# A change to a kernel

A Trainium2 kernel in Tile. Each change is traced through the code before it is run; then its result is given, and at the end why.

## The inputs

From the reference program:

~~~python
D_MODEL = 2048
BATCH = 1
SEQ = 256
DEPTH = 2
N_MEM = 256
N_MIXERS = 2
N_DIFF_LAYERS = (DEPTH + 1) // 2
N_MLA_LAYERS = DEPTH // 2
ROPE_THETA = 500000.0
Q_BLOCK = 128
EPS = 1e-6
DA_HEAD_DIM = 128
DA_HEADS = D_MODEL // (2 * DA_HEAD_DIM)
DA_ROT = DA_HEAD_DIM // 4
MLA_NOPE = 128
MLA_ROPE = 64
MLA_V = 128
MLA_HEADS = D_MODEL // MLA_V
MLA_Q_LORA = D_MODEL // 4
MLA_KV_LORA = D_MODEL // 4
CA_HEADS = 4
CA_HEAD_DIM = 128
D_FF = 4 * D_MODEL
kernel_name = "hybrid_diffattn_mla_memxattn_sqrelu"
_drawn_inputs = setup_inputs
def setup_inputs(seed: int = 0) -> dict:
    key = jax.random.key(seed)
    ks = jax.random.split(key, 22)
    D = D_MODEL
    return {
        "x": _normal(ks[0], (BATCH, SEQ, D), 1.0),
        "mem": _normal(ks[1], (BATCH, N_MEM, D), 1.0),
        "positions": jnp.broadcast_to(jnp.arange(SEQ, dtype=jnp.int32), (BATCH, SEQ)),
        "attn_norm": _gain(ks[2], (DEPTH, D)),
        "cross_norm": _gain(ks[3], (DEPTH, D)),
        "mlp_norm": _gain(ks[4], (DEPTH, D)),
        "mem_norm": _gain(ks[5], (D,)),
        "final_norm": _gain(ks[6], (D,)),
        "da_wqkv": _normal(ks[7], (N_DIFF_LAYERS, D, 3 * D), D ** -0.5),
        "da_lambda": _normal(ks[8], (N_DIFF_LAYERS, 4, DA_HEAD_DIM), 0.1),
        "da_subln": _gain(ks[9], (N_DIFF_LAYERS, 2 * DA_HEAD_DIM)),
        "da_wo": _normal(ks[10], (N_DIFF_LAYERS, D, D), D ** -0.5),
        "mla_wdown": _normal(ks[11], (N_MLA_LAYERS, D, MLA_Q_LORA + MLA_KV_LORA + MLA_ROPE), D ** -0.5),
        "mla_q_norm": _gain(ks[12], (N_MLA_LAYERS, MLA_Q_LORA)),
        "mla_kv_norm": _gain(ks[13], (N_MLA_LAYERS, MLA_KV_LORA)),
        "mla_wuq": _normal(ks[14], (N_MLA_LAYERS, MLA_Q_LORA, MLA_HEADS * (MLA_NOPE + MLA_ROPE)), MLA_Q_LORA ** -0.5),
        "mla_wukv": _normal(ks[15], (N_MLA_LAYERS, MLA_KV_LORA, MLA_HEADS * (MLA_NOPE + MLA_V)), MLA_KV_LORA ** -0.5),
        "mla_wo": _normal(ks[16], (N_MLA_LAYERS, MLA_HEADS * MLA_V, D), (MLA_HEADS * MLA_V) ** -0.5),
        "ca_wq": _normal(ks[17], (DEPTH, D, CA_HEADS * CA_HEAD_DIM), D ** -0.5),
        "ca_wkv": _normal(ks[18], (DEPTH, D, 2 * CA_HEADS * CA_HEAD_DIM), D ** -0.5),
        "ca_wo": _normal(ks[19], (DEPTH, CA_HEADS * CA_HEAD_DIM, D), (CA_HEADS * CA_HEAD_DIM) ** -0.5),
        "mlp_wup": _normal(ks[20], (DEPTH, D, D_FF), D ** -0.5),
        "mlp_wdown": _normal(ks[21], (DEPTH, D_FF, D), D_FF ** -0.5),
    }
def setup_inputs(seed=0):
    import zlib
    import numpy as np
    out = dict(_drawn_inputs(seed))
    spreads = {}
    factors = {'cross_norm': 8.0,
     'mlp_norm': 2.703,
     'mem_norm': 8.0,
     'final_norm': 2.789,
     'da_subln': 3.83,
     'mla_q_norm': 8.0,
     'mla_kv_norm': 8.0}
    for name, (base, spread) in spreads.items():
        noise = np.random.default_rng([zlib.crc32(name.encode()), seed]).standard_normal(out[name].shape)
        drawn = base * np.exp(spread * noise) if base else spread * noise
        out[name] = __import__('jax').numpy.asarray(drawn.astype(out[name].dtype))
    for name, factor in factors.items():
        out[name] = (out[name] * factor).astype(out[name].dtype)
    return out
~~~

## The kernel

This version passes the check below. Parts that the changes do not touch are left out, as marked.

~~~python
import math
from contextlib import ExitStack
import numpy as np
import concourse.bass as bass
import concourse.tile as tile
from concourse import mybir
from concourse._compat import with_exitstack
F32 = mybir.dt.float32
F32R = mybir.dt.float32r
I32 = mybir.dt.int32
AF = mybir.ActivationFunctionType
ALU = mybir.AluOpType
AX = mybir.AxisListType
P = 128
D = 2048
S = 256
NT = 2
CH = 512
# ... lines 19 to 23 left out
EVS = 7
# ... lines 25 to 35 left out
def trunk(ctx, tc, x, xT, mem, memT, positions, gcols, gfinal, lam_vecs, consts, W, out):
    nc = tc.nc
    def pool(name, bufs, space=None):
        kw = {"space": space} if space else {}
        return ctx.enter_context(tc.tile_pool(name=name, bufs=bufs, **kw))
    keep = pool("keep", 1)
    wraw = pool("wraw", RAWS)
    whalf = pool("whalf", 4)
    units = pool("units", 12)
    work = pool("work", 2)
# ... lines 46 to 48 left out
    def nm(s):
        serial[0] += 1
        return f"{s}_{serial[0]}"
    def unit():
        return units.tile([P, 2, 4, S], F32R, tag="unit", name=nm("unit"))
    def bank(tag="ax"):
        return banks.tile([P, CH], F32, tag="bank", name=nm(tag))
# ... lines 56 to 77 left out
                self.waits = None
                self.ready = clock[0] + d
        def due(self):
            if self.waits is not None:
                if not self.waits.done:
                    return math.inf
                self.waits = None
                self.ready = clock[0]
            return self.ready
    def pump():
        while True:
            now = [t for t in side if t.due() <= clock[0]]
            if not now:
                return
            min(now, key=lambda t: (t.ready, t.serial)).step()
    def need(tasks):
        for task in tasks:
            while not task.done:
                nxt = min(side, key=lambda t: (t.due(), t.serial))
                clock[0] = max(clock[0], nxt.due())
                nxt.step()
    class Held:
        def __init__(self, tile):
            self.tile = tile
            self.tasks = []
        def run(self, gen):
            self.tasks.append(Task(gen))
            return self
        def get(self, half, kk, t):
            return self.tile[:, half, kk, t * P : (t + 1) * P]
        def __getitem__(self, i):
            return self.tile[i]
    def side_bank():
        while not free_banks[0]:
            yield 0.5
        free_banks[0] -= 1
        return bank()
    def give_back():
        free_banks[0] += 1
    def mmul(o, stationary, moving, start, stop, alone=True):
        n = 1
        for d in moving.shape[1:]:
            n *= d
        clock[0] += max(0.11, n / 2400 + 0.0133)
        return nc.tensor.matmul(o, stationary, moving, start=start, stop=stop, skip_group_check=not alone)
    def flip(o, src):
        clock[0] += 0.109
        nc.tensor.transpose(o, src, ident)
    def f32(ap):
        return ap.bitcast(F32)
    def load(dst, src, queue=None):
        tc.keep_in_program_order((queue or nc.sync).dma_start(dst, src))
# ... lines 130 to 135 stand in the diff
        raw = raw_tile()
        n = 4 * width
        m = n // loads
        for i in range(loads):
            load(raw[:, i * m : (i + 1) * m], src[:, i * m : (i + 1) * m], queue)
        return halves_of(raw, n, pieces)
    class split_pieces:
# ... lines 143 to 148 stand in the diff
            if at == 0:
# ... lines 150 to 156 stand in the diff
        split = split_pieces(raw, n, pieces)
        for _ in range(pieces):
            split.next()
        return split.halves
    plan = []
    ready = []
    begun = []
    AHEAD = 4
    def fill():
        while len(ready) < AHEAD and plan:
            job = plan.pop(0)
            if callable(job) and job not in begun:
                job.begin()
            if plan and callable(plan[0]):
                begun.append(plan[0])
                plan[0].begin()
            if callable(job):
                ready.append(job())
            else:
                name, i, width = job
                ready.append(split_weights(W[name][i, :, : 4 * width], width))
    taken = [0]
    hooks = {}
    def take():
        fill()
        got = ready.pop(0)
        fill()
        taken[0] += 1
        if taken[0] in hooks:
            for hook in hooks[taken[0]]:
                hook()
        return got
    def unit_part(o, a, h, hi, lo, t, first, last):
        width = o.shape[-1]
        for k in range(2):
            kk = 2 * h + k
            ah, al = a.get(0, kk, t), a.get(1, kk, t)
            wh = hi[:, k * width : (k + 1) * width]
            wl = lo[:, k * width : (k + 1) * width]
            mmul(o, ah, wh, first and kk == 0, False)
            mmul(o, ah, wl, False, False)
            mmul(o, al, wh, False, last and kk == 3)
        pump()
    def matmul_chunk(acts, width=CH, turns=False):
        ps = [bank("mm") for _ in range(NT)]
        n = len(acts)
        def part(u, h, hi, lo, t):
            unit_part(ps[t][:, :width], acts[u], h, hi, lo, t, u == 0, u == n - 1)
        def ready_unit(u):
            need(acts[u].tasks)
        for u in range(n - 2 if turns else n):
            for h, (hi, lo) in enumerate(take()):
                ready_unit(u)
                for t in range(NT):
                    part(u, h, hi, lo, t)
        if turns:
# ... lines 213 to 215 left out
            for t in range(NT):
                for p in parts:
                    part(*p, t)
        return ps
    def chunk_T(acts, dst):
        ps = [bank("mm") for _ in range(2)]
# ... lines 222 to 229 left out
                        at = slice(k * CH + i * P, k * CH + (i + 1) * P)
                        ah, al = acts[u][:, 0, kk, :], acts[u][:, 1, kk, :]
                        first = u == 0 and kk == 0 and i % 2 == 0
                        last = u == n - 1 and kk == 3 and i % 2 == 1
                        mmul(o, hi[:, at], ah, first, False, False)
                        mmul(o, hi[:, at], al, False, False, False)
                        mmul(o, lo[:, at], ah, False, last, False)
                pump()
        def task():
            for p in range(2):
                pair_T(dst, p, ps[p])
            yield T_TURN
        dst.run(task())
    def pair_T(dst, p, ps):
        hi = dst[:, 0, 2 * p : 2 * p + 2, :]
        src = ps.rearrange("p (h q) -> p h q", h=2)
        nc.scalar.copy(hi, src)
        nc.vector.tensor_tensor(dst[:, 1, 2 * p : 2 * p + 2, :], src, f32(hi), ALU.subtract)
    def mm3(o, sh, sl, mh, ml, start, stop):
        mmul(o, sh, mh, start, False)
        mmul(o, sh, ml, False, False)
        mmul(o, sl, mh, False, stop)
    const = work.tile([P, NC_], F32, tag="ev", name="const", padded_shape=[P, CH], bufs=EVS)
    g = keep.tile([P, NG], F32, name="g")
    pos = keep.tile([P, NT], I32, name="pos")
    lamv = work.tile([P, 4, P], F32, tag="ev", name="lamv", bufs=EVS)
    xs = [keep.tile([P, D], F32, name=f"x{t}") for t in range(NT)]
    identr = keep.tile([P, P], F32R, name="identr")
    ident = f32(identr)
    maskr = keep.tile([P, P], F32R, name="maskr")
    mhalf = keep.tile([P, 1], F32, name="mhalf")
    nc.vector.memset(mhalf, -0.5)
    def split(dst, t, src):
        n = src.shape[1]
        hi = dst[:, 0, :n, t * P : (t + 1) * P]
        nc.scalar.copy(hi, src)
        nc.vector.tensor_tensor(dst[:, 1, :n, t * P : (t + 1) * P], src, f32(hi), ALU.subtract)
    def scaled(src, cols):
        tmp = work.tile([P, 4, P], F32, tag="ev", name=nm("xg"), bufs=EVS)
        nc.vector.tensor_tensor(tmp, src, cols.unsqueeze(2).broadcast_to([P, 4, P]), ALU.mult)
        return tmp
    def transpose4(src, pt):
        for k in range(4):
            flip(pt[:, k * P : (k + 1) * P], src[:, k * P : (k + 1) * P])
        return pt.rearrange("p (k t) -> p k t", k=4)
    def given_unit(src, u, gcol, pieces=None):
        dst = Held(unit())
        rows = raw_tile().rearrange("p (k t) -> p k t", t=S)
        for k, n in ((0, 1), (1, 1), (2, 2)) if pieces else ((0, 2), (2, 2)):
            load(rows[:, k : k + n], src[:, 4 * u + k : 4 * u + k + n, :])
            if pieces and k == 0:
                load(g, gcols)
            for i in range(k, k + n):
# ... lines 283 to 293 stand in the diff
        nc.vector.tensor_scalar(r[:, :n], ss, 1.0 / count, EPS, ALU.mult, ALU.add)
        nc.gpsimd.tensor_tensor(r[:, :n], r[:, :n], mhalf.broadcast_to([P, n]), ALU.pow)
        return r
    def row_norm(ss, count):
        tot = small.tile([P, 1], F32, tag="tot", name=nm("tot"))
        nc.vector.tensor_reduce(tot, ss, AX.X, ALU.add)
        return rsqrt_mean(tot, 1, count)
    def times(r, c, keep_name):
        o = small.tile([P, 1], F32, tag="times", name=nm(keep_name))
        nc.vector.tensor_scalar(o, r, c, None, ALU.mult)
        return o
    class Stream:
        def __init__(self, gcol):
            self.gcol = gcol
            self.units = {}
            self.ss = [small.tile([P, 4], F32, tag="ss", name=nm("ss"), bufs=6) for _ in range(NT)]
        def feed(self, c, t, ps):
            if c not in self.units:
                self.units[c] = Held(unit())
            xc = xs[t][:, c * CH : (c + 1) * CH]
            def task():
                sum_squares(self.ss[t][:, c : c + 1], xc)
                yield T_ADD
                pt = transpose4(xc, ps)
                split(self.units[c], t, scaled(pt, g[:, self.gcol + 4 * c : self.gcol + 4 * c + 4]))
                yield T_TURN
            self.units[c].run(task())
        def done(self):
            self.rstd = [row_norm(self.ss[t], D)[:, 0:1] for t in range(NT)]
            return [self.units[c] for c in range(4)]
    class Forms(Stream):
        def __init__(self, gcol):
            super().__init__(gcol)
            self.raw = [raw_tile().rearrange("p (k t) -> p k t", t=P) for _ in range(NT)]
            self.forms = {}
        def form(self, key):
            if key not in self.forms:
                self.forms[key] = Held(unit().rearrange("p a k (h t) -> p a (k h) t", t=P))
            return self.forms[key]
        def pieces(self, key):
            f = self.form(key)
            return f.tasks, lambda half, kk: f[:, half, kk]
        def halves(self, key, x, src):
            f = self.form(key)
            hi = f[:, 0, 4 * x : 4 * x + 4]
            nc.scalar.copy(hi, src)
            nc.vector.tensor_tensor(f[:, 1, 4 * x : 4 * x + 4], src, f32(hi), ALU.subtract)
        def feed(self, c, t, ps):
            xc = xs[t][:, c * CH : (c + 1) * CH]
            def task():
                sum_squares(self.ss[t][:, c : c + 1], xc)
                yield T_ADD
                pt = transpose4(xc, ps)
                rows = self.raw[t][:, 4 * c : 4 * c + 4]
                cols = g[:, self.gcol + 4 * c : self.gcol + 4 * c + 4]
                nc.vector.tensor_tensor(rows, pt, cols.unsqueeze(2).broadcast_to([P, 4, P]), ALU.mult)
# ... lines 350 to 352 left out
        def sums(self):
# ... lines 354 to 356 left out
            for x in range(2):
                views = [self.raw[t][:, 8 * h + 4 * x : 8 * h + 4 * x + 4] for t in range(NT) for h in range(2)]
# ... lines 359 to 361 left out
        def sums_of(self, x, a11, a12, a21, a22):
            for key, o, p, q, op in (
                ("s1", a22, a21, a22, ALU.subtract), ("s3", a21, a11, a21, ALU.subtract),
                ("s2", a22, a22, a11, ALU.subtract), ("s4", a12, a12, a22, ALU.add),
            ):
                nc.vector.tensor_tensor(o, p, q, op)
                self.halves(key, x, o)
                yield
        def done(self):
            self.rstd = [row_norm(self.ss[t], D)[:, 0:1] for t in range(NT)]
            keys = ("s1", "s2", "s3", "s4")
            task = Task(self.sums())
            for key in keys:
                self.form(key).tasks.append(task)
            return self
        def unit_of(self, u):
            return FormUnit(self, u)
    class GivenForms(Forms):
        def __init__(self, units):
            self.units = units
            self.forms = {}
            task = Task(self.sums())
            for key in ("s1", "s2", "s3", "s4"):
                self.form(key).tasks.append(task)
        def sums(self):
            for x in range(2):
                rows = f32(unit()).rearrange("p a k t -> p (a k) t")
                for h in range(2):
                    part = self.units[2 * h + x].tile
                    in_turn(nc.vector.tensor_tensor(rows[:, 4 * h : 4 * h + 4], f32(part[:, 0]), f32(part[:, 1]), ALU.add))
                    yield T_TURN
                views = [rows[:, 4 * h : 4 * h + 4, t * P : (t + 1) * P] for t in range(NT) for h in range(2)]
                for _ in self.sums_of(x, *views):
                    yield T_TURN
        def pieces(self, key):
            if key in self.forms:
                return super().pieces(key)
            t, h = key
            return [], lambda half, kk: self.units[2 * h + kk // 4].get(half, kk % 4, t)
    class FormUnit:
        def __init__(self, forms, u):
            self.tiles = [forms.form((t, u // 2)) for t in range(NT)]
            self.at = 4 * (u % 2)
            self.tasks = [k for f in self.tiles for k in f.tasks]
        def get(self, half, kk, t):
            return self.tiles[t][:, half, self.at + kk]
    def add_residual(t, c, ps):
        xc = xs[t][:, c * CH : (c + 1) * CH]
        nc.vector.tensor_tensor(xc, xc, ps, ALU.add)
    def evacuate(ps, scale):
        e = work.tile([P, CH], F32, tag="ev", name=nm("ev"), bufs=EVS)
        nc.scalar.activation(e[:, : ps.shape[1]], ps, AF.Copy, scale=scale)
        return e
    def rope(view, cos, sin, heads, half):
        a, b = view[:, :, 0:half], view[:, :, half : 2 * half]
# ... lines 417 to 430 stand in the diff
                yield 0.5
            e = evacuate(ps, scale() if given else scale)
            if rot:
                cos, sin, heads, half = rot
                rope(e.rearrange("p (h d) -> p h d", h=heads), cos, sin, heads, half)
            yield T_ROT + given_wait if rot else T_EV
            b = ps
            if spare:
                b = yield from side_bank()
            split(dst, t, transpose4(e, b))
            if spare:
                give_back()
            yield T_TURN
        dst.run(task())
    def values(ps, t, scale, dst):
        hi = dst[:, 0, 2 * t : 2 * t + 2, :].rearrange("p a b -> p (a b)")
        lo = dst[:, 1, 2 * t : 2 * t + 2, :].rearrange("p a b -> p (a b)")
        if scale is None:
            nc.scalar.copy(hi, ps)
            nc.vector.tensor_tensor(lo, ps, f32(hi), ALU.subtract)
            return
        nc.scalar.activation(hi, ps, AF.Copy, scale=scale)
        nc.vector.scalar_tensor_tensor(lo, ps, scale, f32(hi), ALU.mult, ALU.subtract)
    def val(v, half, kb, lo, n):
        return v[:, half, 2 * kb : 2 * kb + 2, :].rearrange("p a b -> p (a b)")[:, lo : lo + n]
    def softmax(sb, n, scale=None):
        w = CH // n
        nmax = small.tile([P, 4], F32, tag="nmax", name=nm("nmax"))
        ssum = small.tile([P, 4], F32, tag="ssum", name=nm("ssum"))
        pr = work.tile([P, CH], F32, tag="ev", name=nm("p"), bufs=EVS)
        nc.vector.tensor_reduce(nmax[:, :n], sb.rearrange("p (n k) -> p n k", n=n), AX.X, ALU.max, negate=True)
        if scale is not None:
            nc.vector.tensor_scalar(nmax[:, :n], nmax[:, :n], scale, None, ALU.mult)
        for i in range(n):
            nc.scalar.activation(
                pr[:, i * w : (i + 1) * w], sb[:, i * w : (i + 1) * w], AF.Exp,
                bias=nmax[:, i : i + 1], scale=1.0 if scale is None else scale, accum_out=ssum[:, i : i + 1],
            )
        rs = small.tile([P, 4], F32, tag="rsum", name=nm("rsum"))
        nc.vector.reciprocal(rs[:, :n], ssum[:, :n])
        return pr, rs
    def prob_T(src, n, pt):
        for i in range(n):
            flip(pt[:, i * P : (i + 1) * P], src[:, i * P : (i + 1) * P])
        o = raw_tile().bitcast(F32R)[:, : 2 * CH].rearrange("p (a c) -> p a c", a=2)
        nc.scalar.copy(o[:, 0, : n * P], pt[:, : n * P])
        nc.vector.tensor_tensor(o[:, 1, : n * P], pt[:, : n * P], f32(o[:, 0, : n * P]), ALU.subtract)
        return o
    def scores(sb, blocks, nk, t, causal):
        m = len(blocks)
        view = sb[:, : m * nk].rearrange("p (m k) -> p m k", m=m)
        masked = causal and nk == P
# ... lines 483 to 492 left out
    def attend4(score_pairs, inputs, v, dst, causal, row_scale=None):
        pTs = [raw_tile().bitcast(F32R).rearrange("p (a b c d) -> p a b c d", a=2, b=2, c=2) for _ in range(2)]
        def probs(t, heads, nk):
            sb = yield from side_bank()
            scores(sb, [score_pairs(h, nk) for h in heads], nk, t, False)
            if causal:
                view = sb[:, : len(heads) * nk].rearrange("p (m k) -> p m k", m=len(heads))[:, :, t * P :]
                nc.vector.tensor_tensor(view, view, f32(maskr).unsqueeze(1).broadcast_to([P, len(heads), P]), ALU.add)
            pr, rs = softmax(sb, len(heads), row_scale and row_scale[t])
            nc.vector.tensor_tensor(
                pr.rearrange("p (h k) -> p h k", k=nk), pr.rearrange("p (h k) -> p h k", k=nk),
                rs[:, : len(heads)].unsqueeze(2).broadcast_to([P, len(heads), nk]), ALU.mult,
# ... lines 505 to 508 left out
            for p in range(heads[0] // 2, heads[-1] // 2 + 1):
                at = (2 * p - heads[0]) * nb
                src = pt[:, at : at + 2 * nb].rearrange("p (h b) q -> p h b q", b=nb)
                hi = pTs[p][:, 0, :, :nb, t * P : (t + 1) * P]
                nc.scalar.copy(hi, src)
                nc.vector.tensor_tensor(pTs[p][:, 1, :, :nb, t * P : (t + 1) * P], src, f32(hi), ALU.subtract)
# ... lines 515 to 565 left out
    def attend_diff(q, k, v, dst, coef, subcols, slack):
        def block(t, heads, out):
            nk = (t + 1) * P
            sb = yield from side_bank()
            comps = [s for h in heads for s in (2 * h, 2 * h + 1)]
            scores(sb, [[(q, s, k[:, 0, s, :nk], k[:, 1, s, :nk])] for s in comps], nk, t, True)
            n = 2 * len(heads)
            pr, rs = softmax(sb, n)
            nc.vector.tensor_tensor(rs[:, :n], rs[:, :n], coef[:, :n], ALU.mult)
            a = work.tile([P, S], F32, tag="a", name=nm("a"))
            for i in range(len(heads)):
# ... lines 577 to 579 left out
                nc.vector.tensor_scalar(ai, p1, rs[:, 2 * i + 1 : 2 * i + 2], None, ALU.mult)
                nc.vector.scalar_tensor_tensor(ai, p0, rs[:, 2 * i : 2 * i + 1], ai, ALU.mult, ALU.add)
# ... lines 582 to 591 left out
            for i, h in enumerate(heads):
# ... lines 593 to 598 left out
        def normed(t, blocks, out):
# ... lines 600 to 602 left out
            ss = small.tile([P, 2], F32, tag="ss2", name=nm("ss2"))
# ... lines 604 to 606 left out
            os = work.tile([P, CH], F32, tag="ev", name=nm("os"), bufs=EVS)
            for h in range(2):
                nc.scalar.activation(os[:, h * S : (h + 1) * S], po[:, h * S : (h + 1) * S], AF.Copy, scale=r[:, h : h + 1])
            yield T_NORM + slack
            pt = transpose4(os, po)
            for i in range(4):
                hi = dst[:, 0, i, t * P : (t + 1) * P]
                nc.scalar.activation(hi, pt[:, i], AF.Copy, scale=subcols[:, i : i + 1])
                nc.vector.scalar_tensor_tensor(dst[:, 1, i, t * P : (t + 1) * P], pt[:, i], subcols[:, i : i + 1], f32(hi), ALU.mult, ALU.subtract)
# ... lines 616 to 640 left out
        plan.extend(j for line in mlp_lines[l] for item in line for j in item.jobs)
# ... lines 642 to 654 left out
    class Seven:
# ... lines 656 to 659 left out
        def __init__(self, name, chunk, b=None):
            self.name, self.chunk, self.b = name, chunk, b
            self.raw = {}
# ... lines 663 to 665 left out
        def fetch(self, i, j, x):
            raw = raw_tile()
            load(raw, self.source(i, j, x))
            return raw
        def begin(self, p, x):
            r, other = self.raw, None
# ... lines 672 to 678 left out
            if other is not None:
                in_turn(nc.vector.tensor_tensor(r[p, x], r[p, x], other, ALU.add))
        def added(self, o, block, x):
            tc.keep_in_program_order(nc.gpsimd.dma_start(o, self.source(*block, x), accum_op=ALU.add))
        def spent(self, p, x):
            if p in self.ADDED:
                after, block = self.ADDED[p]
                self.raw[after, x] = self.raw[p, x]
                self.added(self.raw[p, x], block, x)
        def job(self, p, x):
            def run():
                split = split_pieces(self.raw[p, x], 4 * CH, 2)
# ... lines 691 to 698 left out
        def products(self, a, u, copied, out):
            p, x = u
            tasks, form = a.pieces(self.A[p])
# ... lines 702 to 716 left out
            def add(o, p, q, op=ALU.add):
                nc.vector.tensor_tensor(o, p, q, op)
            def row(tag):
                return work.tile([P, CH], F32, tag="ev", name=nm(tag), bufs=EVS)
            c, b = copied, self.banks
            if p in ("p1", "p5"):
                c[p] = row(p)
                nc.scalar.copy(c[p], o)
            elif p == "p2":
                out(0, 0, o, row("r"))
            elif p == "p6":
                u2, c22 = c["p1"], c["p5"]
                u3, c12 = row("u3"), row("c12")
                add(u2, b["p6"], u2)
                add(c12, b["p3"], u2, ALU.subtract)
                out(0, 1, c12, c12)
                add(u3, b["p7"], u2)
                add(c22, c22, u3, ALU.subtract)
                out(1, 1, c22, c22)
                c["u3"] = u3
            elif p == "p4":
                u3 = c["u3"]
                add(u3, b["p4"], u3)
                out(1, 0, u3, u3)
    class Chained(Seven):
        def begin(self, p, x):
            r = self.raw
            if p in self.B:
                r[p, x] = self.fetch(*self.B[p], x)
            elif p == "p5":
                r[p, x], r["p7", x] = r["p1", x], self.fetch(0, 1, x)
                in_turn(nc.vector.tensor_tensor(r[p, x], r[p, x], r["p7", x], ALU.add))
        def spent(self, p, x):
            if p == "p5":
                self.added(self.raw["p7", x], (1, 1), x)
# ... lines 752 to 773 left out
        line, rest = first[:6], first[6:] + rest
        pairs = []
        held = None
# ... lines 777 to 783 left out
                    pairs.append(("p4", held))
            held = by["p4"]
        extra = len(rest) - len(pairs) - 5
        for n, (p, (x0, x1)) in enumerate(pairs):
            line.append(x0)
            if p == "p3" and extra > 0 and n > 6:
                line.append(rest.pop(0))
                extra -= 1
            line += [x1, rest.pop(0)]
        line += rest[:2] + held + rest[2:]
        return line, down(MLP_BLOCKS - 1)
    mlp_lines = {l: mlp_line(l) for l in range(2)}
    def diff_line(gi):
        values_of = lambda g: [("da_wqkv", 12 * g + 8 + u, CH) for u in range(4)]
        others = values_of(0) if gi == 0 else [("da_wo", 4 * c + gi - 1, CH) for c in range(4)]
        others = [Item(None, None, [job]) for job in others + values_of(gi + 1)]
        seven = Chained("da_wqkv", 3 * (gi + 1)).items()
        line, others = (others[:1], others[1:]) if gi else (others[:2], others[2:])
        for n in (1, 1, 1, 0, 1, 2, 1) if gi else (1, 1, 0, 0, 1, 2, 1):
            line += seven[:2] + others[:n]
            del seven[:2], others[:n]
        return line
    diff_lines = [diff_line(gi) for gi in range(3)]
    plan_k("da_wqkv", 8)
    for line in diff_lines:
        plan.extend(j for item in line for j in item.jobs)
    plan_rows("da_wo", 2)
    plan_k("ca_wkv0", 4)
    plan_rows("da_wo", 3)
    plan_cross(0)
    plan_mlp(0)
    plan_k("mla_wdown", 8, 3 * P)
    plan_k("mla_wdown_end", 4, 320)
    def plan_q(gi):
        plan.append(("mla_uq_rope", gi, 256))
        plan.append(("mla_uq", gi, CH))
    plan_q(0)
    for gi in range(4):
        if gi > 1:
            plan_rows("mla_wo", gi - 2)
        if gi == 0:
            plan_q(1)
        plan_k("mla_ukv", 2, start=2 * gi)
        if 0 < gi < 3:
            plan_q(gi + 1)
    plan_rows("mla_wo", 2)
    plan_k("ca_wkv1", 4)
    plan_rows("mla_wo", 3)
    plan_cross(1)
    plan_mlp(1)
    first = raw_tile()
    for i in range(4):
        load(first[:, i * CH : (i + 1) * CH], W["da_wqkv"][0][:, i * CH : (i + 1) * CH], nc.scalar)
# ... lines 837 to 843 stand in the diff
        nc.tensor.matmul(idle, blank[:, :P], blank, start=True, stop=True)
# ... lines 845 to 850 stand in the diff
        if 0 < u < 3:
            ready.append(split_weights(W["da_wqkv"][u], CH, loads=2))
            plan.pop(0)
    posf = keep.tile([P, NT], F32, name="posf")
    cos = keep.tile([P, NT, NF], F32, name="cos")
    sin = keep.tile([P, NT, NF], F32, name="sin")
    ang, turn = (
        work.tile([P, 4, 32], F32, tag=f"rope{i}", name=n, bufs=1)
        .rearrange("p a b -> p (a b)")[:, : NT * NF].rearrange("p (t f) -> p t f", t=NT)
        for i, n in enumerate(("ang", "turn"))
    )
    lp = work.tile([P, 2, P], F32, tag="a", name="lp")
    ls = keep.tile([P, 2], F32, name="ls")
    coef = keep.tile([P, 4], F32, name="coef")
    gsub = keep.tile([P, 4], F32, name="gsub")
    gq = keep.tile([P, 4], F32, name="gq")
    def x_pieces(at, n):
        for t, c in [(t, c) for t in range(NT) for c in range(4)][at : at + n]:
            xc = xs[t][:, c * CH : (c + 1) * CH]
            load(xc, x[t * P : (t + 1) * P, c * CH : (c + 1) * CH])
            sum_squares(norm.ss[t][:, c : c + 1], xc)
    def first_norm():
        x_pieces(6, 2)
        load(lamv, lam_vecs)
        norm.rstd = [row_norm(norm.ss[t], D)[:, 0:1] for t in range(NT)]
        da_scales.append(keep2(norm.rstd, SC_DA, "rq"))
        da_scales.append(keep2(norm.rstd, 1.0, "r1"))
        lambdas()
    def tables():
        nc.vector.tensor_copy(posf, pos)
        for t in range(NT):
            nc.vector.tensor_scalar(ang[:, t], const[:, C_FREQ : C_FREQ + NF], posf[:, t : t + 1], None, ALU.mult)
        MAGIC = 1.5 * 2.0**23
        PI_LE = 3.1415925
        nc.vector.tensor_scalar(turn, ang, 1.0 / (2.0 * math.pi), MAGIC, ALU.mult, ALU.add)
        nc.vector.tensor_scalar(turn, turn, MAGIC, None, ALU.subtract)
        for part in (6.28125, 0.0019350051879882812, 2.0 * math.pi - 6.28125 - 0.0019350051879882812):
            nc.vector.scalar_tensor_tensor(ang, turn, -part, ang, ALU.mult, ALU.add)
        nc.vector.tensor_scalar(ang, ang, PI_LE, -PI_LE, ALU.min, ALU.max)
        nc.scalar.activation(sin, ang, AF.Sin)
        nc.vector.tensor_scalar(turn, ang, math.pi / 2.0, -2.0 * math.pi, ALU.is_gt, ALU.mult)
        nc.vector.scalar_tensor_tensor(ang, ang, math.pi / 2.0, turn, ALU.add, ALU.add)
        nc.vector.tensor_scalar(ang, ang, PI_LE, -PI_LE, ALU.min, ALU.max)
        nc.scalar.activation(cos, ang, AF.Sin)
        nc.scalar.copy(identr, const[:, C_ID : C_ID + P])
        nc.scalar.copy(maskr, const[:, C_MASK : C_MASK + P])
    def lambdas():
        lv = lamv.rearrange("p (a b) d -> p a b d", b=2)
        nc.vector.tensor_tensor(lp, lv[:, :, 0, :], lv[:, :, 1, :], ALU.mult)
        nc.vector.tensor_reduce(ls, lp, AX.X, ALU.add)
        nc.scalar.activation(ls, ls, AF.Exp)
        nc.vector.memset(coef, 1.0)
        nc.vector.tensor_tensor(coef[:, 1:2], ls[:, 1:2], ls[:, 0:1], ALU.subtract)
        nc.vector.tensor_scalar(coef[:, 1:2], coef[:, 1:2], -LAMBDA_INIT, None, ALU.add)
        nc.vector.tensor_copy(coef[:, 3:4], coef[:, 1:2])
        for i in range(2):
            nc.vector.tensor_scalar(gq[:, 2 * i : 2 * i + 2], g[:, G_Q + 2 * i : G_Q + 2 * i + 2], SC_MLA, None, ALU.mult)
            nc.vector.tensor_scalar(gsub[:, 2 * i : 2 * i + 2], g[:, G_SUB : G_SUB + 2], 1.0 - LAMBDA_INIT, None, ALU.mult)
    mem_rstd = []
    def mem_norm():
        for t in range(NT):
            ss = small.tile([P, 4], F32, tag="ss", name=nm("ss"), bufs=6)
            rows = raw_tile()
# ... lines 914 to 917 left out
            k = keep.tile([P, 1], F32, name=nm("memr"))
            nc.vector.tensor_copy(k, r[:, 0:1])
            mem_rstd.append(k)
    def keep2(rs, scale, tag):
        o = []
        for t in range(NT):
            k = small.tile([P, 1], F32, tag=tag, name=nm(tag), bufs=4)
            nc.vector.tensor_scalar(k, rs[t], scale, None, ALU.mult)
            o.append(k)
        return o
    def mem_keys(m):
        mk = Held(unit())
        ps = matmul_chunk(m)
        for t in range(NT):
            heads_T(ps[t], t, mem_rstd[t], mk)
# ... lines 933 to 935 left out
        ps = matmul_chunk(m, turns=True)
# ... lines 937 to 960 left out
        held = ahead.pop(0) + project_kv(0)
# ... lines 962 to 988 left out
    def mlp(l, norm, gnext):
# ... lines 990 to 993 left out
        def out(b, c, t, src, r, wait):
# ... lines 995 to 997 left out
            def task():
                nc.scalar.activation(r, src, AF.Relu, scale=rstd[t])
# ... lines 1000 to 1006 left out
        def finish_chunk(of, ps, nxt):
            for t in range(NT):
                if of.kind == "up":
                    r = work.tile([P, CH], F32, tag="ev", name=nm("ev"), bufs=EVS)
# ... lines 1011 to 1019 left out
        def run(line, nxt=None):
# ... lines 1021 to 1045 left out
        line, end = mlp_lines[l]
# ... lines 1047 to 1057 left out
    da_scales = []
    made = []
    def tables_in():
        load(const, consts)
        load(pos, positions)
        x_pieces(0, 2)
    def forms_of_x():
        made.append(GivenForms(acts))
    hooks[1] = (tables_in,)
    hooks[2] = (lambda: x_pieces(2, 2), tables, forms_of_x,)
    hooks[3] = (lambda: x_pieces(4, 2),)
    hooks[4] = (first_norm,)
    hd = DA_ROT // 2
    def rotation(t):
        return cos[:, t, :hd], sin[:, t, :hd], 4, hd
    def chunk_steps(units_in, finish):
        n = len(units_in)
        ps = [bank("mm") for _ in range(NT)]
        for u, act in enumerate(units_in):
            need(act.tasks)
            for h, (hi, lo) in enumerate(take()):
                for t in range(NT):
                    unit_part(ps[t], act, h, hi, lo, t, u == 0, u == n - 1)
            if u == n - 1:
                finish(ps)
            yield
    def value_steps(dst):
        def finish(ps):
            v = unit()
            for t in range(NT):
                values(ps[t], t, da_scales[1][t], v)
            dst.append(v)
        yield from chunk_steps(acts, finish)
    def output_steps(o):
        for c in range(4):
            def finish(ps):
                for t in range(NT):
                    add_residual(t, c, ps[t])
            yield from chunk_steps([o], finish)
    def rotated_T(src, r, t, i, dst, free):
        nc.scalar.activation(r, src, AF.Copy, scale=da_scales[i][t])
        rope(r.rearrange("p (h d) -> p h d", h=4), *rotation(t))
        def task():
            yield T_ROT + 4.0
            while not free():
                yield 0.5
            b = yield from side_bank()
            split(dst, t, transpose4(r, b))
            give_back()
            yield T_TURN
        dst.run(task())
    def attend_group(q, k, v, slack):
        o = Held(unit())
        attend_diff(q, k, lambda: v[0] if v else None, o, coef, gsub, slack)
        return o
    q, k = Held(unit()), Held(unit())
# ... lines 1114 to 1120 stand in the diff
        o = attend_group(q, k, v, 5.0)
        nq, nk, nv = Held(unit()), Held(unit()), []
        other = value_steps(v) if gi == 0 else output_steps(before)
        other_then = value_steps(nv)
        def produced(t, c, src, r, o=o, pair=(nq, nk)):
            rotated_T(src, r, t, c, pair[c], lambda: all(task.done for task in o.tasks))
        for item in line:
            if item.of is not None:
                item.of.products(made[0], item.u, copied, produced)
            elif next(other, 0) == 0:
                next(other_then)
        next(other_then, 0)
        q, k, v, before = nq, nk, nv, o
    free_banks[0] += 1
    o = attend_group(q, k, v, 0.0)
    m = []
    def memory_unit(c):
        if c == 1:
            mem_norm()
        m.append(given_unit(memT, c, G_MEM))
    project_group(before, each=memory_unit)
    mk = mem_keys(m)
    norm = Stream(G_CROSS)
    project_group(o, norm)
    norm = cross(0, norm, m, mk)
    norm = mlp(0, norm, G_ATTN + 16)
    acts = norm.done()
    rk = keep2(norm.rstd, 1.0, "r1")
    hm = MLA_ROPE // 2
    krope = Held(raw_tile().bitcast(F32R)[:, : 4 * S].rearrange("p (a k t) -> p a k t", a=2, k=2))
    LAT = 3 * P
    def latent_piece(es, at, ps, lo, n):
        for t in range(NT):
            nc.scalar.activation(es[t][:, at : at + n], ps[t][:, lo : lo + n], AF.Copy, scale=rk[t])
    def latent(es, gcols):
        dst = Held(unit())
        def task(t):
            yield T_LAT
            b = yield from side_bank()
            split(dst, t, scaled(transpose4(es[t], b), gcols))
            give_back()
            yield T_TURN
        for t in range(NT):
            ss = small.tile([P, 1], F32, tag="ssl", name=nm("ssl"))
            sum_squares(ss, es[t])
            r = rsqrt_mean(ss, 1, CH)
            nc.scalar.activation(es[t], es[t], AF.Copy, scale=r[:, 0:1])
            dst.run(task(t))
        return dst
    def latent_rows():
        return [work.tile([P, CH], F32, tag="ev", name=nm("lat"), bufs=EVS) for _ in range(NT)]
    eq, ekv = latent_rows(), latent_rows()
    ps = matmul_chunk(acts, LAT)
    latent_piece(eq, 0, ps, 0, LAT)
    ps = matmul_chunk(acts, LAT)
    latent_piece(eq, LAT, ps, 0, CH - LAT)
    latent_piece(ekv, 0, ps, CH - LAT, 2 * LAT - CH)
    cq = latent(eq, gq)
    ps = matmul_chunk(acts, 320)
    latent_piece(ekv, 2 * LAT - CH, ps, 0, 2 * P)
    ropes = []
    for t in range(NT):
        e = work.tile([P, 2, P], F32, tag="a", name=nm("kr"))
        nc.vector.memset(e, 0.0)
        nc.scalar.activation(e[:, 0, 0:64], ps[t][:, 2 * P : 2 * P + 64], AF.Copy, scale=rk[t])
        ropes.append(e)
    ckv = latent(ekv, g[:, G_KV : G_KV + 4])
    def shared_key():
        for t in range(NT):
            e = ropes[t]
            rope(e[:, 0:1, 0:64], cos[:, t, hd:], sin[:, t, hd:], 1, hm)
            nc.vector.tensor_copy(e[:, 1, 64:128], e[:, 0, 0:64])
        yield T_ROT
        b = yield from side_bank()
        for t in range(NT):
            pt = b[:, 2 * t * P : 2 * (t + 1) * P]
            for i in range(2):
                flip(pt[:, i * P : (i + 1) * P], ropes[t][:, i, :])
        for t in range(NT):
            split(krope, t, b[:, 2 * t * P : 2 * (t + 1) * P].rearrange("p (k t) -> p k t", k=2))
        give_back()
        yield T_TURN
    def project_q(gi):
        qr, q = Held(unit()[:, :, :2]), Held(unit())
        ps = matmul_chunk([cq], 256)
        def rotated(ps):
            es = []
            for t in range(NT):
                e = evacuate(ps[t][:, :256], 1.0)
                rope(e[:, :256].rearrange("p (h d) -> p h d", h=4), cos[:, t, hd:], sin[:, t, hd:], 4, hm)
                es.append(e)
            yield T_ROT
            b = yield from side_bank()
            for t in range(NT):
                pt = b[:, 2 * t * P : 2 * (t + 1) * P]
                for i in range(2):
                    flip(pt[:, i * P : (i + 1) * P], es[t][:, i * P : (i + 1) * P])
            for t in range(NT):
                split(qr, t, b[:, 2 * t * P : 2 * (t + 1) * P].rearrange("p (k t) -> p k t", k=2))
            give_back()
            yield T_TURN
        qr.run(rotated(ps))
        if gi == 0:
            krope.run(shared_key())
        chunk_T([cq], q)
        return [qr, q]
    def project_kv(gi):
        k, v = Held(unit()), unit()
        chunk_T([ckv], k)
        ps = matmul_chunk([ckv])
        for t in range(NT):
            values(ps[t], t, None, v)
        return [k, v]
    def attend_latent(held, o):
        qr, q, k, v = held
        attend4(
            lambda h, nk: [
                (q, h, k[:, 0, h, :nk], k[:, 1, h, :nk]),
                (qr, h // 2, krope[:, 0, h % 2, :nk], krope[:, 1, h % 2, :nk]),
# ... lines 1240 to 1247 left out
    ss = [small.tile([P, 4], F32, tag="ss", name=nm("ss"), bufs=6) for _ in range(NT)]
    def finish(c, t, ps):
        cc = slice(c * CH, (c + 1) * CH)
        sum_squares(ss[t][:, c : c + 1], xs[t][:, cc])
        if c < 3:
            nc.gpsimd.tensor_tensor(xs[t][:, cc], xs[t][:, cc], gf[:, cc], ALU.mult)
            return
        r = row_norm(ss[t], D)
        for i in (3, 0, 1, 2):
            cc = slice(i * CH, (i + 1) * CH)
            y = xs[t][:, cc]
            if i == 3:
                nc.vector.scalar_tensor_tensor(y, y, r[:, 0:1], gf[:, cc], ALU.mult, ALU.mult)
            elif i == 2:
                nc.vector.tensor_scalar(y, y, r[:, 0:1], None, ALU.mult)
            else:
                nc.scalar.activation(y, y, AF.Copy, scale=r[:, 0:1])
# ... lines 1265 to 1335 left out
~~~

## The check

Each version is built for the chip and then run in the instruction-level simulator with its race detector on. The run must end, and the outputs must be finite and agree with the reference within bounds. A version can fail by a data race, a semaphore race, a deadlock, NaN or inf, wrong values, a read of memory that it has not written, or a refusal by the build. The simulator fills memory that was never written with NaN and refuses most reads of bytes that still belong to an earlier tile. Tile gives a tile its slot at its first write; tiles of one tag take their slots in the order in which the code first writes them, while other ready work may be reordered; a deadlock over slots is found when the kernel is built.

## Change 1, to the kernel above

~~~diff
--- before.py
+++ after.py
@@ -130,6 +130,8 @@
     def in_turn(ins):
         tc.stamp_issue_order_token(ins.ins, "weights")
         return ins
+    def opening(ins):
+        tc.stamp_issue_order_token(ins.ins, "opening")
     def raw_tile():
         return wraw.tile([P, 4 * CH], F32, tag="raw", name=nm("raw"))
     def split_weights(src, width, pieces=2, loads=1, queue=None):
@@ -143,6 +145,7 @@
         def __init__(self, raw, n, pieces):
             self.raw, self.n, self.m, self.i = raw, n, n // pieces, 0
             self.halves = []
+            self.placed = None
         def next(self):
             m, i = self.m, self.i
             at = i * m % (self.n // 2)
@@ -150,7 +153,9 @@
                 self.halves.append([whalf.tile([P, 2 * CH], F32R, tag=tag, name=nm(tag)) for tag in ("whi", "wlo")])
             hi, lo = (w[:, at : at + m] for w in self.halves[-1])
             r = self.raw[:, i * m : (i + 1) * m]
-            nc.scalar.copy(hi, r)
+            cast = nc.scalar.copy(hi, r)
+            if self.placed:
+                self.placed(cast)
             in_turn(nc.vector.tensor_tensor(lo, r, f32(hi), ALU.subtract))
             self.i += 1
     def halves_of(raw, n=4 * CH, pieces=2):
@@ -283,11 +288,13 @@
                 if pieces:
                     pieces.next()
                 raw, hi, gain = rows[:, i], dst[:, 0, i], g[:, gcol + 4 * u + i : gcol + 4 * u + i + 1]
-                nc.scalar.activation(hi, raw, AF.Copy, scale=gain)
+                part = nc.scalar.activation(hi, raw, AF.Copy, scale=gain)
+                if pieces:
+                    opening(part)
                 nc.vector.scalar_tensor_tensor(dst[:, 1, i], raw, gain, f32(hi), ALU.mult, ALU.subtract)
         return dst
     def sum_squares(acc, src):
-        junk = work.tile([P, CH], mybir.dt.bfloat16, tag="junk", name=nm("junk"), bufs=1)
+        junk = work.tile([P, CH], mybir.dt.bfloat16, tag="a", name=nm("junk"))
         nc.scalar.activation(junk[:, : src.shape[1]], src, AF.Square, accum_out=acc)
     def rsqrt_mean(ss, n, count, extra=None):
         r = small.tile([P, 4], F32, tag="rs", name=nm("rs"))
@@ -417,14 +424,13 @@
         c = cos.unsqueeze(1).broadcast_to([P, heads, half])
         s = sin.unsqueeze(1).broadcast_to([P, heads, half])
         m = [work.tile([P, heads, half], F32, tag=f"rope{i}", name=nm("rope"), padded_shape=[P, 4, 32], bufs=1) for i in range(2)]
-        n = [work.tile([P, heads, half], F32, tag=f"rope{i + 2}", name=nm("rope"), padded_shape=[P, 4, 32], bufs=1) for i in range(2)]
         e = nc.gpsimd
-        e.tensor_tensor(m[0], a, c, ALU.mult)
+        e.tensor_tensor(m[0], a, s, ALU.mult)
         e.tensor_tensor(m[1], b, s, ALU.mult)
-        e.tensor_tensor(n[0], b, c, ALU.mult)
-        e.tensor_tensor(n[1], a, s, ALU.mult)
-        e.tensor_tensor(a, m[0], m[1], ALU.subtract)
-        e.tensor_tensor(b, n[0], n[1], ALU.add)
+        e.tensor_tensor(a, a, c, ALU.mult)
+        e.tensor_tensor(b, b, c, ALU.mult)
+        e.tensor_tensor(a, a, m[1], ALU.subtract)
+        e.tensor_tensor(b, b, m[0], ALU.add)
     def heads_T(ps, t, scale, dst, rot=None, spare=False, given=None, given_wait=0.0):
         def task():
             while given and not given():
@@ -837,7 +843,7 @@
     plan.pop(0)
     warm = keep.tile([P, 1], F32, name="warm")
     nc.scalar.activation(warm, mhalf, AF.Exp)
-    blank = work.tile([P, CH], mybir.dt.bfloat16, tag="junk", name="blank", bufs=1)
+    blank = work.tile([P, CH], mybir.dt.bfloat16, tag="a", name="blank")
     nc.vector.memset(blank, 0.0)
     idle = bank()
     for _ in range(WARM):
@@ -845,6 +851,7 @@
     acts = []
     norm = Stream(G_ATTN)
     pieces = split_pieces(first, 4 * CH, 4)
+    pieces.placed = opening
     ready.append(pieces.halves)
     for u in range(4):
         acts.append(given_unit(xT, u, G_ATTN, pieces if u == 0 else None))
@@ -1114,7 +1121,7 @@
     for i, dst in enumerate((q, k)):
         ps = matmul_chunk(acts)
         for t in range(NT):
-            heads_T(ps[t], t, lambda i=i, t=t: da_scales[i][t], dst, rotation(t), given=lambda: da_scales, given_wait=8.0 if i else 12.0, spare=True)
+            heads_T(ps[t], t, lambda i=i, t=t: da_scales[i][t], dst, rotation(t), given=lambda: da_scales, given_wait=8.0 if i else 12.0 + 3.0 * t, spare=True)
     v, before, copied = [], None, {}
     free_banks[0] -= 1
     for gi, line in enumerate(diff_lines):
~~~

### Trace

1. The hunks in diff order.
 - `opening(ins)` stamps an issue-order token "opening" on an instruction; no memory.
 - `split_pieces` gains `self.placed = None`; `next` keeps the ScalarE cast as `cast` and calls `self.placed(cast)` if set.
 - `given_unit` stamps its ScalarE activation with `opening` when `pieces` is given.
 - `sum_squares`: `junk` moves from tag "junk" (bufs=1) to tag "a" (pool default 2), bf16 [P, 512].
 - `rope`: tags rope2 and rope3 vanish; the rotation is done partly in place with m[0], m[1].
 - `heads_T` caller: `given_wait` becomes 12.0 + 3.0*t for i = 0.
 - `blank` moves to tag "a".
 - `pieces.placed = opening` before the first `given_unit`.

2. Token order. `opening` receives `ins` and reads `ins.ins`, as `in_turn` does with the result of `nc.vector.tensor_tensor`. `nc.scalar.copy` and `nc.scalar.activation` must return the same kind of object; `load` passes a DMA's result onward, and `in_turn` a VectorE one. ScalarE calls of the same builder style return an instruction likewise. `opening` returns None, but neither caller uses its result.
 Sequence for u = 0 with `pieces`: groups (0,1), (1,1), (2,2), so i = 0, 1, 2, 3. Each trip calls `pieces.next()`, which stamps the cast, then stamps the activation: cast0, act0, cast1, act1, cast2, act2, cast3, act3. All are on ScalarE. Can program order on them form a cycle? cast i needs the quarter i load of `first` on the scalar queue; act i needs the rows load on sync. None needs a later ScalarE instruction. `if pieces:` tests an object with no `__len__` printed, so it is truthy; lines 143 to 148 are shown in the diff and hold only `__init__` and `next`. No cycle.

3. `self.placed` for other users. `split_weights` and `job` construct their own `split_pieces`, where `placed` is None, so `if self.placed` skips. `__init__` sets it before any `next`. The name `cast` collides with nothing printed. Closed.

4. Rope arithmetic. Old: a' = a·c − b·s, b' = b·c + a·s. New, in order: m0 = a·s; m1 = b·s; a = a·c; b = b·c; a = a − m1 = a·c − b·s; b = b + m0 = b·c + a·s. Both products with s are taken before a or b is overwritten. The values agree, with the same roundings.
 Shapes: a, b are [P, heads, half], heads 4, half 16 for the differential part, 4 and 32 for `hm`, 1 and 32 for the shared key. m is padded to [P, 4, 32]. c and s are broadcast views, as before.

5. Is in-place writing on GpSimd safe? `e.tensor_tensor(a, a, c, ALU.mult)` has an output identical to in0. Each element is read before its own result is written, with the same pattern; `rsqrt_mean` does the same with `r[:, :n]`. Consecutive Pool instructions: the Trainium skill's GPSIMD page says program order is no barrier between Q7 cores, but core k serves partitions 16k to 16k+15 of each instruction. All rope operands cover the same 128 partitions, so no core reads another's output; Tile adds dependencies as well. `a = a·c` overwrites what m0 reads: WAR, tracked through the tile. Each core handles its own share in order, and views `a`, `b` are disjoint column ranges of `e`. Closed.

6. Were rope2/rope3 used elsewhere? `ang` and `turn` use `f"rope{i}"` with i in 0, 1, i.e. rope0 and rope1, which remain with bufs=1. The slot of `ang` is freed at its last access in `tables`, before the first rope's m write in code order. Hook 2 runs `tables` during the k take counts; the first `heads_T` task runs only once `da_scales` is filled by `first_norm` at hook 4, after `tables`. Order unchanged.

7. Tag "a" size and number. Members: `lp` [P, 2, P] F32 = 1024 bytes, `a` [P, S] F32 = 1024 bytes, `e` "kr" [P, 2, P] F32 = 1024 bytes, now `junk` and `blank` [P, 512] bf16 = 1024 bytes. Slot size unchanged at 1024; two slots. Space: the junk slot (1 KiB) and rope2, rope3 (512 bytes each) go away. The total falls by 2 KiB.

8. Deadlock over tag "a": holders of both slots that stay live while a third tile of the tag must be written first. Longest holder: `ropes` in the latent part. Both t write `e` with `nc.vector.memset(e, 0.0)` after `ps` of the third chunk. Two kr tiles fill both slots. They remain live until `shared_key` flips them, and `shared_key` is a task queued in `project_q(0)`.
 After them comes `ckv = latent(ekv, ...)`, whose loop runs `sum_squares(ss, es[t])` immediately for t = 0, 1. `sum_squares` allocates `junk` with tag "a", first written by the ScalarE Square. That write comes third in tag order after the two kr tiles, so it needs a kr slot freed.

9. Does the kr release depend on this junk? kr release needs the two rope calls, copies, and the flips in `shared_key`. Code order: ckv's sum_squares(t=0) → `rsqrt_mean` → `activation(es[t], ...)` → its task; later `project_q(0)` runs `krope.run(shared_key())`. Data dependence: shared_key needs `ropes`, cos, sin, a side bank and ident, not ckv. But tile slots: its rope calls use m tiles of rope0/rope1 tags, first written after the m tiles of `rotated` in code or task order; `rotated` for gi = 0 needs `cq`'s matmul through `qr`, not ckv. `cq` was built before the kr tiles; its sum_squares precede them.

10. PSUM slots and in-order engines need the same test. The junk Square is on ScalarE. Can later ScalarE instructions overtake it? Tile reorders ready work by priority, so a waiting Square need not block others in the scheduler. But the bank tag order: the side bank for `latent(ekv)`'s tasks is first written by `transpose4(es[t], b)`, a TensorE write depending on ckv's scaled es, hence on junk. T_LAT and T_ROT are left out. If a ckv task takes its bank before the `shared_key` bank is written, then the bank tag order puts ckv's first. The ckv bank is symbolic until its first write; the next bank in the tag must be first written afterwards.

11. That order rule decides. `latent(ekv)` tasks are run and enter `side` before `krope.run(shared_key())`, and before it stand `matmul_chunk([cq], 256)`, whose matmuls advance the clock. Tiles of one tag are first written in code order: ckv's bank comes before `shared_key`'s bank `b`, and the flips into the latter release kr. Chain: flips of kr → bank tile b → ckv's bank first write → es scaled → rstd → junk Square → slot of tag "a" → kr release → flips of kr. This is closed.

12. Test of the escape: could ckv's task come after? `shared_key` needs only `rope` and a bank; the rope order behind `rotated`, whose ev tiles are evacuated from `ps` banks. The ckv tasks have T_LAT on an earlier start; `shared_key` starts after an added chunk of matmuls of at least 24 × 0.12. The printed order favours the cycle, though T_LAT against T_ROT is unseen.

13. Earlier places. `blank` and Stream junk occupy slots briefly; `lp` lives from `lambdas` to the reduce; the `a` tile in `attend_diff` is released by its flips, and the visible `finish` calls of sum_squares feed a task whose wait is not held by that tile. Memory reads: every byte of `blank` is memset first.

14. Forecast: arithmetic, tokens and space close. The two kr tiles hold both slots of tag "a" while `latent(ekv)` must write `junk` third, so a build-time slot cycle is the leading fault.

Verdict before the run: it deadlocks (chance of passing: 22 in 100).

### Result

The version deadlocked.

~~~text
DeadlockException: Deadlock detected!
Tile junk_2008_10393 (needed by I-10394, InstActivation from kernel.py::298) is waiting for a slot of tag 'a' of pool 'work' (bufs=2); all of that tag's slots are held by kr_2004_10385, kr_2005_10388.
Tile whi_2018_10412 (needed by I-10414, InstTensorCopy from kernel.py::156) is waiting for a slot of tag 'whi' of pool 'whalf' (bufs=4); all of that tag's slots are held by whi_1995_10317, whi_1997_10321, whi_2000_10351, whi_2002_10355.
If the tiles on a line above must be live at the same time, raise bufs= for their tag or give some of them another tag.
  line 1340, in kernel: nc, arrays = build(*_layout(inputs))
  line 1335, in build: with tile.TileContext(nc, schedule_with_timeline_sim=True) as tc, tc.manual_schedule(engines={mybir.EngineType.PE}):
~~~

## Trying a fix

Steps 8 and 11 found this: kr_2004 and kr_2005 hold both slots of tag 'a' while junk_2008 waits. The 'whi' line likely follows, its four holders awaiting stalled matmuls. The repair must write both latent junk tiles before the kr tiles; reordering does so without more SBUF.

~~~diff
--- before.py
+++ after.py
@@ -1186,4 +1186,5 @@
     ps = matmul_chunk(acts, 320)
     latent_piece(ekv, 2 * LAT - CH, ps, 0, 2 * P)
+    ckv = latent(ekv, g[:, G_KV : G_KV + 4])
     ropes = []
     for t in range(NT):
@@ -1192,5 +1193,4 @@
         nc.scalar.activation(e[:, 0, 0:64], ps[t][:, 2 * P : 2 * P + 64], AF.Copy, scale=rk[t])
         ropes.append(e)
-    ckv = latent(ekv, g[:, G_KV : G_KV + 4])
     def shared_key():
         for t in range(NT):
~~~

Each junk now ends with its own Square, so the two kr tiles get the slots without waiting for `shared_key`. The next printed junk after them belongs to a later norm, whose input needs attention and so krope. The third chunk's `ps` banks are held past the ckv sums, but those sums need no later bank. SBUF is unchanged. A later fault in left-out code, hidden by this stop, is the remaining risk. Chance of passing: 80 in 100.

The patched version passed the check.

The pass confirms that junk before kr closes the build fault, a cure for the check; the patched version was not run on a chip. It keeps the whole change, but the kr tiles now wait for the junk slots, so the third chunk's `ps` banks, which the kr copies read, stay held until then.

"Steps 8 and 11 found this" overreaches: the message names no bank. "The repair must write both latent junk tiles before" is false: the message itself offers more bufs or another tag.

## Why change 1 failed

The deciding rule is the slot rule: tiles of one tag are first written in code order, so a third tile cannot enter a two-slot tag while the release of both holders depends on it.

The return edge is likely TensorE order, since the message quotes `tc.manual_schedule(engines={mybir.EngineType.PE})`. The Square gives the sum that scales `es[t]`, the ckv transposes read `es[t]`, and the flips that release kr would stand after those transposes in that order.

Before the change kr was also in "a", but `junk` had its own tag, so the Square waited for no kr tile.

On a chip. The build stops while the instructions are being ordered, so no program exists and nothing reaches a chip.

The trace in hindsight. Step 8 decided it: its third write to tag "a" is the one that the message reports.

Step 11's return edge, "ckv's bank comes before", names bank order; the message names no bank, and TensorE's manual order likely gives the same link. Its timing is a guess over the left-out `T_LAT` and `T_ROT`, as step 12 admits; the exact stuck transpose is not named.

Step 6, "during the k take counts", is false: q's chunk comes first, so take 2 falls in it (takes 1 to 4).

Step 13's "released by its flips" rests on left-out lines. Its claim that the visible `finish` calls of `sum_squares` feed a task has no printed support: the one printed `finish` with that call makes it directly, and the printed calls inside a task are those of the two `feed` methods.

Step 1 says diff order but lists the `heads_T` caller before `blank` and `pieces.placed`, though in the diff the caller's hunk is last. Nothing rests on that.

To carry over. When a scratch tile is moved into a shared tag, list every tile of that tag that stays live across its call, and, where they can fill its slots, check that at least one of them can be released without work that waits for the scratch's own result, be it through data, an engine's fixed order or another slot.
